# A change to a kernel

A Trainium2 kernel in raw Bass for eight cores. Each change is traced through the code before it is run; then its result is given, and at the end why.

## The inputs

From the reference program:

~~~python
D_MODEL = 1024
BATCH = 16
SEQ = 2048
DEPTH = 2
N_MIXERS = 2
N_HEADS = 16
N_KV_HEADS = 4
HEAD_DIM = 64
GROUP = N_HEADS // N_KV_HEADS
Q_DIM = N_HEADS * HEAD_DIM
KV_DIM = N_KV_HEADS * HEAD_DIM
QKV_DIM = Q_DIM + 2 * KV_DIM
WINDOW = 128
BLOCK = 128
ROPE_THETA = 10000.0
CONV_WIDTH = 3
CONV_DIM = D_MODEL
D_FF = 2816
RMS_EPS = 1e-6
NEG_INF = -1e30
N_ATTN_LAYERS = (DEPTH + 1) // 2
N_CONV_LAYERS = DEPTH // 2
kernel_name = "hybrid_swa_shortconv_encoder"
def setup_inputs(seed: int = 0) -> dict:
    key = jax.random.key(seed)
    ks = jax.random.split(key, 12)
    f32 = jnp.float32
    def dense(k, shape, fan_in):
        return jax.random.normal(k, shape, f32) * fan_in ** -0.5
    return {
        "x": jax.random.normal(ks[0], (BATCH, SEQ, D_MODEL), f32),
        "positions": jnp.arange(SEQ, dtype=jnp.int32),
        "attn_w_qkv": dense(ks[1], (N_ATTN_LAYERS, D_MODEL, QKV_DIM), D_MODEL),
        "attn_sink": 0.5 * jax.random.normal(ks[2], (N_ATTN_LAYERS, N_HEADS), f32),
        "attn_w_o": dense(ks[3], (N_ATTN_LAYERS, Q_DIM, D_MODEL), Q_DIM),
        "conv_w_in": dense(ks[4], (N_CONV_LAYERS, D_MODEL, 3 * CONV_DIM), D_MODEL),
        "conv_w": dense(ks[5], (N_CONV_LAYERS, CONV_WIDTH, CONV_DIM), CONV_WIDTH),
        "conv_w_out": dense(ks[6], (N_CONV_LAYERS, CONV_DIM, D_MODEL), CONV_DIM),
        "norm_gains": 1.0 + 0.05 * jax.random.normal(ks[7], (DEPTH, 4, D_MODEL), f32),
        "ffn_w_gate_up": dense(ks[8], (DEPTH, D_MODEL, 2 * D_FF), D_MODEL),
        "ffn_conv_w": dense(ks[9], (DEPTH, CONV_WIDTH, D_FF), CONV_WIDTH),
        "ffn_w_down": dense(ks[10], (DEPTH, D_FF, D_MODEL), D_FF),
    }
~~~

## The kernel

This version passes the check below. Parts that the changes do not touch are left out, as marked.

~~~python
import contextlib
import math
import numpy as np
import concourse.bass as bass
import concourse.mybir as mybir
from concourse.bass_utils import run_bass_kernel_spmd
from concourse.alu_op_type import AluOpType as ALU
F32 = mybir.dt.float32
BF16 = mybir.dt.bfloat16
I32 = mybir.dt.int32
AF = mybir.ActivationFunctionType
D = 1024
S = 2048
NCH = 8
DFF = 2816
NFF = 22
EPS = 1e-6
PI = math.pi
PI_S = 3.1415925
NTOK = 4096
XW = 516
SKEW = 28.0
C_G = 0
C_CW = 64
C_FCW = 88
C_INVF = 220
C_PM = 222
C_MLO = 350
C_MHI = 478
C_TOT = 606
def push(h, v):
    i = len(h)
    h.append(v)
    while i > 0:
        j = (i - 1) >> 1
        if h[j] <= v:
            break
        h[i] = h[j]
        i = j
    h[i] = v
# ... lines 41 to 58 left out
class Op:
    __slots__ = ("eng", "fn", "dur", "vt", "preds", "dsem", "nbytes", "tab", "idx",
                 "succ", "left", "ready", "tok", "know", "pen", "slack")
    def __init__(self, eng, fn, dur, vt, dsem, nbytes, tab, pen):
        self.pen = pen
        self.eng = eng
        self.fn = fn
        self.dur = dur
        self.vt = vt
        self.dsem = dsem
        self.nbytes = nbytes
        self.tab = tab
        self.preds = set()
class Eng:
    def __init__(self, name, sem, is_pe=False):
        self.name = name
        self.sem = sem
        self.is_pe = is_pe
        self.cnt = 0
        self.known = {}
        self.seq = []
        self.now = {}
        self.later = []
        self.free = 0.0
class DSem:
    def __init__(self, sem):
        self.sem = sem
        self.cnt = 0
        self.prev = None
class Buf:
    __slots__ = ("w", "r", "excl")
    def __init__(self, excl=False):
        self.w = None
        self.r = []
        self.excl = excl
class Item:
    __slots__ = ("ap", "buf", "dsem", "edge", "sw")
    def __init__(self, ap, dsem=None, excl=False):
        self.ap = ap
        self.buf = Buf(excl)
        self.edge = Buf()
        self.dsem = dsem
class Ring:
    def __init__(self, items):
        self.items = items
        self.i = 0
        self.pending = []
        self.after = ()
    def next(self):
        it = self.items[self.i % len(self.items)]
        self.i += 1
        return it
class Banks:
    def __init__(self, items):
        self.idle = list(items)
    def get(self):
        return self.idle.pop(0)
    def put(self, it):
        self.idle.append(it)
class Graph:
    TABLE_LOAD = 1.3
    LAT = 0.1
    LAT_PE = 0.6
    LAT_DMA = 1.5
    def __init__(self, engs):
        self.ops = []
        self.engs = engs
        self.vt = 0.0
        self.slack = 0.0
    def op(self, eng, fn, dur, reads=(), writes=(), dsem=None, nbytes=0, tab=None, after=(), pen=3.0):
        o = Op(eng, fn, dur, self.vt, dsem, nbytes, tab, pen)
        o.idx = len(self.ops)
        o.slack = self.slack
        p = o.preds
        for b in reads:
            if b.w is not None:
                p.add(b.w)
            if b.excl:
                for t in b.r:
                    if t.eng is not eng:
                        p.add(t)
        for b in writes:
            p.update(b.r)
            if b.w is not None:
                p.add(b.w)
        p.update(after)
        if dsem is not None:
            if dsem.prev is not None:
                p.add(dsem.prev)
            dsem.prev = o
        for b in reads:
            b.r.append(o)
        for b in writes:
            b.w = o
            b.r = []
        p.discard(o)
        self.ops.append(o)
        return o
# ... lines 157 to 249 left out
def replay(eng, e):
    for it in eng.seq:
        if it[0] == "w":
            e.wait_ge(it[1], it[2])
        else:
            it[1](e).then_inc(it[2], it[3])
def t_mm(n):
    return max(0.03, n / 2400.0 + 0.0025)
def t_act(n, ptr=False):
    return 0.185 + n / 1200.0 + (0.093 if ptr else 0.0)
def t_dve(n, rate=1):
    return (151 + n / rate) / 960.0
def t_stt(n):
    return (208 + n) / 960.0
def f_mm(out, lhsT, rhs, start, stop):
    return lambda e: e.matmul(out, lhsT=lhsT, rhs=rhs, start=start, stop=stop)
def f_act(out, in_, func, scale=None, bias=None):
    kw = {}
    if scale is not None:
        kw["scale"] = scale
    if bias is not None:
        kw["bias"] = bias
    return lambda e: e.activation(out=out, in_=in_, func=func, **kw)
def f_tt(out, in0, in1, o):
    return lambda e: e.tensor_tensor(out=out, in0=in0, in1=in1, op=o)
def f_ts(out, in0, s1, s2, o0, o1=None):
    if o1 is None:
        return lambda e: e.tensor_scalar(out=out, in0=in0, scalar1=s1, scalar2=None, op0=o0)
    return lambda e: e.tensor_scalar(out=out, in0=in0, scalar1=s1, scalar2=s2, op0=o0, op1=o1)
def f_stt(out, in0, scalar, in1, o0, o1):
    return lambda e: e.scalar_tensor_tensor(out=out, in0=in0, scalar=scalar, in1=in1, op0=o0, op1=o1)
def f_copy(out, in_):
    return lambda e: e.tensor_copy(out=out, in_=in_)
def f_memset(ap, v):
    return lambda e: e.memset(ap, v)
def f_dma(out, in_):
    return lambda e: e.dma_start(out=out, in_=in_)
class Sub:
    def __init__(self, k, t0, t1, col, pool):
        self.k = k
        self.t0 = t0
        self.t1 = t1
        self.col = col
        self.pool = pool
    def win(self, lag):
        a = self.t0 - lag if self.t0 > 0 else 0
        b = self.t1 - lag if self.t1 < NTOK else NTOK
        return a, b
CELLS = (0, 258, XW)
CUT7 = 3842
def cells(a, b):
    return [i for i in range(2) if CELLS[i] < b and a < CELLS[i + 1]]
def build_program():
    nc = bass.Bass("TRN2", target_bir_lowering=False)
    def din(name, shape, dt=F32):
        return nc.dram_tensor(name, list(shape), dt, kind="ExternalInput").ap()
# ... lines 306 to 316 left out
    yT = nc.dram_tensor("yT", [2, D, S], F32, kind="ExternalOutput").ap()
    hd = nc.dram_tensor("hd", [D, NTOK], F32).ap()
    tabd = nc.dram_tensor("tabd", [3, 32, S], F32).ap()
    bqk = nc.dram_tensor("bqk", [10, 128, 1024], BF16).ap()
    bv = nc.dram_tensor("bv", [2, 128, 1024], BF16).ap()
    bo = nc.dram_tensor("bo", [8, 128, 1024], BF16).ap()
    bin_ = nc.dram_tensor("bin", [24, 128, 1024], BF16).ap()
    bout = nc.dram_tensor("bout", [8, 128, 1024], BF16).ap()
    bgu = nc.dram_tensor("bgu", [2, 44, 128, 1024], BF16).ap()
    bd = nc.dram_tensor("bd", [2, 8, 128, DFF], BF16).ap()
    with contextlib.ExitStack() as es:
        E = es.enter_context
        sem = lambda n: E(nc.semaphore(n))
        PE = Eng("pe", sem("s_pe"), is_pe=True)
        ACT = Eng("act", sem("s_act"))
        DVE = Eng("dve", sem("s_dve"))
        POOL = Eng("pool", sem("s_pool"))
        SP = Eng("sp", sem("s_sp"))
# ... lines 335 to 338 left out
        def dsem(n):
            d = DSem(sem(n))
            all_dsems.append(d)
            return d
        def sb(name, shape, dt):
            return E(nc.sbuf_tensor(name, shape, dt))
        def ring(name, n, shape, dt, dma=False):
            return Ring([Item(sb(f"{name}{i}", shape, dt), dsem(f"d_{name}{i}") if dma else None)
                         for i in range(n)])
        class Stream:
            def __init__(self, i):
# ... lines 350 to 352 left out
                self.act = sb(f"act{i}_", [128, NFF, XW], BF16)
                self.gs = ring(f"gs{i}_", 2, [128, XW], F32, True)
                self.yc = ring(f"gc{i}_", 2, [128, 512], F32, True)
                self.hl = Ring([self.gs.items[0], self.yc.items[0], self.gs.items[1], self.yc.items[1]])
                self.w = ring(f"w{i}_", 5, [128, 1024], BF16, True)
                self.sq = ring(f"sq{i}_", 2, [128, 512], BF16)
                self.rs = ring(f"rs{i}_", 1, [128, 512], F32)
# ... lines 360 to 363 left out
                self.st2 = [[dsem(f"d_su{i}_{c}_{p}") for p in range(2)] for c in range(NCH)]
                self.after = ()
                for k, it in enumerate(self.hl.items):
                    it.sw = dsem(f"d_hs{i}_{k}")
            def xcells(self, c, a, b):
                return [self.xB[c][k] for k in cells(a, b)]
            def acells(self, j, a, b):
                return [self.actB[j][k] for k in cells(a, b)]
        streams = [Stream(0), Stream(1)]
        hns = sb("hns", [128, NCH, 512], BF16)
        q_t = [sb(f"q{i}", [128, 2, 2048], BF16) for i in range(2)]
        k_t = [sb(f"k{i}", [128, 2, 512], BF16) for i in range(3)]
        v_t = [sb(f"v{i}", [128, 16, 128], BF16) for i in range(3)]
        cosT = Item(sb("cosT", [128, 512], F32))
        sinT = Item(sb("sinT", [128, 512], F32))
# ... lines 379 to 381 left out
        t2_r = ring("t2", 1, [128, 512], F32)
        pt_r = ring("pt", 6, [128, 512], BF16)
        rec_r = ring("rec", 2, [128, 512], F32)
        xs_r = ring("xs", 2, [128, 512], F32, True)
        wq_r = ring("wq", 3, [128, 1024], BF16, True)
        for i in range(2):
            xs_r.items[i].sw = dsem(f"d_xss{i}")
        for rg in (wq_r, streams[0].w):
            for i, it in enumerate(rg.items):
                it.sw = dsem(f"d_sw{len(rg.items)}_{i}")
        sqs_r = ring("sqs", 2, [128, 512], BF16)
# ... lines 393 to 395 left out
        pm = sb("pm", [128, 128], BF16)
        mlo4 = sb("mlo4", [128, 512], BF16)
        mhi4 = sb("mhi4", [128, 512], BF16)
        zo = sb("zo", [128, 4, 128], BF16)
        es4 = sb("es4", [128, 512], BF16)
        epst = sb("epst", [128, 1], F32)
        sinks = sb("sinks", [1, 16], F32)
# ... lines 403 to 407 left out
        bank = [Item(E(nc.psum_tensor(f"ps{i}", [128, 512], F32)), excl=True) for i in range(8)]
# ... lines 409 to 413 left out
        def hcells(c, a, b):
            return [hdB[c][k] for k in range(len(marks) - 1) if marks[k] < b and a < marks[k + 1]]
        hnsB = [Buf() for _ in range(NCH)]
        qB = [[[Buf() for _ in range(4)] for _ in range(4)] for _ in range(2)]
        kB = [[Buf() for _ in range(2)] for _ in range(3)]
        vB = [[Buf() for _ in range(4)] for _ in range(3)]
        cstB, constB, esB = Buf(), Buf(), Buf()
        tabB = [[Buf() for _ in range(4)] for _ in range(3)]
        cosB, sinB = [Buf() for _ in range(4)], [Buf() for _ in range(4)]
        def gcol(l, j, c):
            return cst[:, C_G + (l * 4 + j) * 8 + c: C_G + (l * 4 + j) * 8 + c + 1]
        castB = {}
        late = [False]
        def dma(dst, src, nb, reads, writes, hw, sw, after=()):
            if late[0]:
                return op(POOL, f_dma(dst, src), 0.55, reads, writes, dsem=sw, nbytes=nb, after=after)
            return op(SP, f_dma(dst, src), 0.4, reads, writes, dsem=hw, nbytes=nb, after=after)
        def load_w(rg, key, dst, src, n):
            for fn in rg.pending:
                fn()
            rg.pending = []
            it = rg.next()
            if key in castB:
                op(SP, f_dma(it.ap[:, 0:n], dst), 0.4, [castB[key]], [it.buf], dsem=it.dsem, nbytes=256 * n)
                return it
            castB[key] = Buf()
            op(POOL, f_dma(it.ap[:, 0:n], src), 0.55, [], [it.buf], dsem=it.sw, nbytes=512 * n, after=rg.after)
            sem_ = cast_sems[len(castB) % 8]
            def keep():
                op(SP, f_dma(dst, it.ap[:, 0:n]), 0.4, [it.buf], [castB[key]], dsem=sem_, nbytes=256 * n,
                   after=it.buf.r[-1:])
            rg.pending.append(keep)
            return it
        def mm(out, lhsT, rhs, first, last, reads, wbuf, n):
            return op(PE, f_mm(out, lhsT, rhs, first, last), t_mm(n), reads, [wbuf])
        def rstd(ss, n, rs):
            op(ACT, f_act(rs.ap[:, 0:n], ss.ap[:, 0:n], AF.Ln, scale=1.0 / D, bias=epst[:, 0:1]),
               t_act(n, True), [ss.buf, constB], [rs.buf], tab="exp")
            op(ACT, f_act(rs.ap[:, 0:n], rs.ap[:, 0:n], AF.Exp, scale=-0.5), t_act(n), [rs.buf], [rs.buf], tab="exp")
        op(SP, f_dma(cst[:, :], cstd[:, :]), 0.4, [], [cstB], dsem=misc[0], nbytes=310000)
        op(SP, f_dma(sinks[0:1, :], sinkd[:, :]), 0.4, [], [esB], dsem=misc[1], nbytes=64)
        op(DVE, f_memset(ones[:, :], 1.0), 0.2, [], [constB])
        op(DVE, f_memset(epst[:, :], EPS), 0.1, [], [constB])
        op(DVE, f_memset(zo[:, :, :], 0.0), 0.6, [], [constB])
        for n in range(4):
            op(DVE, f_memset(zo[32 * n:32 * n + 1, n, 64:128], 1.0), 0.1, [], [constB])
        op(DVE, f_memset(es4[:, :], 0.0), 0.5, [], [constB])
        op(DVE, f_memset(hs[:, :, :], 0.0), 0.2, [], hsB)
        op(DVE, f_copy(pm[:, :], cst[:, C_PM:C_PM + 128]), 0.25, [cstB], [constB])
        for i in range(4):
            op(DVE, f_copy(mlo4[:, i * 128:(i + 1) * 128], cst[:, C_MLO:C_MLO + 128]), 0.25, [cstB], [constB])
            op(DVE, f_copy(mhi4[:, i * 128:(i + 1) * 128], cst[:, C_MHI:C_MHI + 128]), 0.25, [cstB], [constB])
        for i in range(3):
            op(POOL, f_memset(v_t[i][:, :, 64:128], 1.0), 2.0, [], vB[i])
        op(ACT, f_act(es16[0:1, :], sinks[0:1, :], AF.Exp), 0.2, [esB], [esB], tab="exp")
        for n in range(4):
            for gg in range(4):
                h_ = 4 * n + gg
                op(DVE, f_ts(es4[32 * n:32 * n + 1, gg * 128:(gg + 1) * 128], ones[0:1, 0:128],
                             es16[0:1, h_:h_ + 1], None, ALU.mult), 0.25, [esB, constB], [constB])
        def rope_tables():
            gs_i, gc_i = streams[0].gs.items + streams[1].gs.items, streams[0].yc.items
            posi = gs_i[0]
            pos_i = posi.ap[:, 0:512].bitcast(I32)
            ang, uu, ki, a2 = gs_i[1], gs_i[2], gc_i[0], gc_i[1]
            ki_i = ki.ap[:, :].bitcast(I32)
            A, U, A2 = ang.ap[:, 0:512], uu.ap[:, 0:512], a2.ap[:, 0:512]
            outs = [t1_r.items[0], t1_r.items[1], t2_r.items[0]]
            op(SP, f_dma(pos_i, posd[:, :]), 0.4, [], [posi.buf], dsem=misc[2], nbytes=262144)
            op(DVE, f_ts(A, pos_i, cst[:, C_INVF:C_INVF + 1], None, ALU.mult), 0.7, [posi.buf, cstB], [ang.buf])
            for (off, dests) in ((0.0, ((0, 1.0), (1, -1.0))), (PI / 2, ((2, 1.0),))):
                d = t_dve(512, 2)
                op(DVE, f_ts(A2, A, off, None, ALU.add), d, [ang.buf], [a2.buf])
                op(DVE, f_ts(U, A2, 1.0 / (2 * PI), None, ALU.mult), d, [a2.buf], [uu.buf])
                op(DVE, f_copy(ki_i, U), d, [uu.buf], [ki.buf])
                op(DVE, f_copy(U, ki_i), d, [ki.buf], [uu.buf])
                op(DVE, f_stt(A2, U, -2 * PI, A2, ALU.mult, ALU.add), 0.7, [uu.buf, a2.buf], [a2.buf])
                op(DVE, f_ts(U, A2, PI, None, ALU.is_gt), d, [a2.buf], [uu.buf])
                op(DVE, f_stt(A2, U, -2 * PI, A2, ALU.mult, ALU.add), 0.7, [uu.buf, a2.buf], [a2.buf])
                op(DVE, f_ts(U, A2, -PI, None, ALU.is_lt), d, [a2.buf], [uu.buf])
                op(DVE, f_stt(A2, U, 2 * PI, A2, ALU.mult, ALU.add), 0.7, [uu.buf, a2.buf], [a2.buf])
                op(DVE, f_ts(A2, A2, -PI_S, PI_S, ALU.max, ALU.min), d, [a2.buf], [a2.buf])
                for (di, sc) in dests:
                    o = outs[di]
                    op(ACT, f_act(o.ap[:, :], A2, AF.Sin, scale=sc), t_act(512), [a2.buf], [o.buf], tab="sin")
                    for qd in range(4):
                        op(SP, f_dma(tabd[di, :, qd * 512:(qd + 1) * 512], o.ap[32 * qd:32 * qd + 32, :]), 0.4,
                           [o.buf], [tabB[di][qd]], dsem=tab_sems[16 + 4 * di + qd], nbytes=65536)
        def x_src(t, c):
            return xT[t // 4, c * 128:(c + 1) * 128, (t % 4) * 512:(t % 4) * 512 + 512]
        def a_norm(t, pool):
            st = streams[t] if t < 2 else None
            src = []
            def load(c):
                xi = xs_r.next()
                dma(xi.ap[:, :], x_src(t, c), 262144, [], [xi.buf], xi.dsem, xi.sw)
                return xi.ap[:, :], [xi.buf]
            for c in range(NCH):
                if st is not None:
                    xc = st.xcells(c, 0, XW)
                    op(SP, f_dma(st.x[:, c, 0:512], x_src(t, c)), 0.4, [], xc, dsem=st.st[c][0], nbytes=262144)
                    src.append((st.x[:, c, 0:512], xc))
            ss = pool.get()
            for c in range(NCH):
                xa, xb = src[c] if st is not None else load(c)
                sq = sqs_r.next()
                op(ACT, f_act(sq.ap[:, :], xa, AF.Square), t_act(512), xb, [sq.buf])
                mm(ss.ap[:, :], ones[:, :], sq.ap[:, :], c == 0, c == NCH - 1, [sq.buf, constB], ss.buf, 512)
            rs = rss_r.next()
            rstd(ss, 512, rs)
            pool.put(ss)
            for c in range(NCH):
                xa, xb = src[c] if st is not None else load(c)
                op(DVE, f_stt(hns[:, c, :], xa, gcol(0, 0, c), rs.ap[:, :], ALU.mult, ALU.mult),
                   t_stt(512), xb + [rs.buf, cstB], [hnsB[c]])
        def a_tables(t):
            p0 = (t % 4) * 512
            for r in range(4):
                dma(cosT.ap[32 * r:32 * r + 32, :], tabd[2, :, p0:p0 + 512], 65536, [tabB[2][t % 4]], [cosB[r]],
                    tab_sems[r], tab_sems[8 + r])
                dma(sinT.ap[32 * r:32 * r + 32, :], tabd[1 - r % 2, :, p0:p0 + 512], 65536, [tabB[1 - r % 2][t % 4]],
                    [sinB[r]], tab_sems[4 + r], tab_sems[12 + r])
        def load_q(kind, i):
            return load_w(wq_r, (kind, i), (bqk if kind == "qk" else bv)[i], (wqk if kind == "qk" else wv)[i], 1024)
        def a_rope(unit, dst, dst_bufs, pool):
            slot = load_q("qk", unit)
            bk = pool.get()
            for k in range(8):
                mm(bk.ap[:, :], slot.ap[:, k * 128:(k + 1) * 128], hns[:, k, :], k == 0, k == 7,
                   [slot.buf, hnsB[k]], bk.buf, 512)
            qb = qb_r.next()
            op(ACT, f_act(qb.ap[:, :], bk.ap[:, :], AF.Copy), t_act(512), [bk.buf], [qb.buf])
            t1 = t1_r.next()
            op(DVE, f_tt(t1.ap[:, :], bk.ap[:, :], cosT.ap[:, :], ALU.mult), t_dve(512), [bk.buf] + cosB, [t1.buf])
            pool.put(bk)
            sw = pool.get()
            mm(sw.ap[:, :], pm[:, :], qb.ap[:, :], True, True, [qb.buf, constB], sw.buf, 512)
            t2 = t2_r.next()
            op(DVE, f_tt(t2.ap[:, :], sw.ap[:, :], sinT.ap[:, :], ALU.mult), t_dve(512), [sw.buf] + sinB, [t2.buf])
            pool.put(sw)
            op(DVE, f_tt(dst, t1.ap[:, :], t2.ap[:, :], ALU.add), t_dve(512), [t1.buf, t2.buf], dst_bufs)
        def a_kv(t, pool):
            a_tables(t)
            for np_ in range(2):
                a_rope(8 + np_, k_t[t % 3][:, np_, :], [kB[t % 3][np_]], pool)
            w0 = load_q("v", 0)
            w1 = load_q("v", 1)
            for b in range(4):
                bk = pool.get()
                for k in range(8):
                    ws = w0 if k < 4 else w1
                    mm(bk.ap[:, 0:256], hns[:, k, b * 128:(b + 1) * 128], ws.ap[:, (k % 4) * 256:(k % 4) * 256 + 256],
                       k == 0, k == 7, [ws.buf, hnsB[k]], bk.buf, 256)
                op(ACT, f_act(v_t[t % 3][:, 4 * b:4 * b + 4, 0:64],
                              bk.ap[:, 0:256].rearrange("p (n d) -> p n d", d=64), AF.Copy),
                   t_act(256), [bk.buf], [vB[t % 3][b]])
                pool.put(bk)
        def a_q(t, pool):
            for np_ in range(2):
                for gg in range(4):
                    a_rope(np_ * 4 + gg, q_t[t % 2][:, np_, gg * 512:(gg + 1) * 512],
                           [qB[t % 2][2 * np_ + hf][b] for hf in range(2) for b in range(4)], pool)
        def a_att(t, spool, opool, after):
            nb = 16
            for b in range(4):
                i = (t % 4) * 4 + b
                for n in range(4):
                    np_, lo = n // 2, (n % 2) * 64
                    qs = q_t[t % 2][lo:lo + 64, np_, :].rearrange("p (g t) -> p g t", g=4)[:, :, b * 128:(b + 1) * 128]
                    qbuf = qB[t % 2][n][b]
                    pts = []
                    for kb in (i - 1, i, i + 1):
                        if not 0 <= kb < nb:
                            continue
                        tk = (t - t % 4) + kb // 4
                        bk = spool.get()
                        mm(bk.ap[:, :], k_t[tk % 3][lo:lo + 64, np_, (kb % 4) * 128:(kb % 4) * 128 + 128], qs,
                           True, True, [kB[tk % 3][np_], qbuf], bk.buf, 512)
                        pt = pt_r.next()
                        op(ACT, f_act(pt.ap[:, :], bk.ap[:, :], AF.Exp, scale=0.125), t_act(512),
                           [bk.buf], [pt.buf], tab="exp", after=after, pen=15.0)
                        spool.put(bk)
                        if kb != i:
                            mk = mlo4 if kb < i else mhi4
                            op(DVE, f_tt(pt.ap[:, :], pt.ap[:, :], mk[:, :], ALU.mult), t_dve(512, 2),
                               [pt.buf, constB], [pt.buf])
                        pts.append((tk, kb, pt))
                    od = opool.get()
                    for ii, (tk, kb, pt) in enumerate(pts):
                        mm(od.ap[:, :], v_t[tk % 3][:, (kb % 4) * 4 + n, :], pt.ap[:, :], ii == 0, False,
                           [vB[tk % 3][kb % 4], pt.buf], od.buf, 512)
                    mm(od.ap[:, :], zo[:, n, :], es4[:, :], False, True, [constB], od.buf, 512)
                    rc = rec_r.next()
                    op(ACT, f_act(rc.ap[64:128, :], od.ap[64:128, :], AF.Ln), t_act(512), [od.buf], [rc.buf], tab="exp")
                    op(ACT, f_act(rc.ap[64:128, :], rc.ap[64:128, :], AF.Exp, scale=-1.0), t_act(512),
                       [rc.buf], [rc.buf], tab="exp")
                    op(DVE, f_tt(qs, od.ap[0:64, :].rearrange("p (g t) -> p g t", g=4),
                                 rc.ap[64:128, :].rearrange("p (g t) -> p g t", g=4), ALU.mult), t_dve(512),
                       [od.buf, rc.buf], [qbuf])
                    opool.put(od)
        LAG = (0, 1, 2)
        def pre_norm(st, sub, lag, l, gj):
            w0, w1 = sub.win(lag)
            n, c0 = w1 - w0, sub.col
            ss = st.pool.get()
            for c in range(NCH):
                sq = st.sq.next()
                xc = st.xcells(c, c0, c0 + n)
                op(ACT, f_act(sq.ap[:, 0:n], st.x[:, c, c0:c0 + n], AF.Square), t_act(n), xc, [sq.buf])
                mm(ss.ap[:, 0:n], ones[:, :], sq.ap[:, 0:n], c == 0, c == NCH - 1, [sq.buf, constB], ss.buf, n)
            rs = st.rs.next()
            rstd(ss, n, rs)
            st.pool.put(ss)
            for c in range(NCH):
                xc = st.xcells(c, c0, c0 + n)
                op(DVE, f_stt(st.xbf[:, c, 2 * c0 + 1:2 * c0 + 1 + n], st.x[:, c, c0:c0 + n], gcol(l, gj, c),
                              rs.ap[:, 0:n], ALU.mult, ALU.mult), t_stt(n), xc + [rs.buf, cstB], xc)
        def fronts(st, subs, ph):
            lag = LAG[ph]
            for si, sub in enumerate(subs):
                w0, w1 = sub.win(lag)
                n, c0 = w1 - w0, sub.col
                cur = [b for c in range(NCH) for b in st.xcells(c, c0, c0 + n)]
                if w0 > 0:
                    if si == 0:
                        src, rb = hnsave[:, ph, :].rearrange("p (c o) -> p c o", o=1), [hnsaveB[ph]]
                    else:
                        pv = subs[si - 1]
                        pw0, pw1 = pv.win(lag)
                        pn = pw1 - pw0
                        src = st.xbf[:, :, 2 * pv.col + pn:2 * pv.col + pn + 1]
                        rb = [b for c in range(NCH) for b in st.xcells(c, pv.col, pv.col + pn)]
                    op(DVE, f_copy(st.xbf[:, :, 2 * c0:2 * c0 + 1], src), 0.2, rb + cur, [st.frontB[si]])
                if si == len(subs) - 1 and w1 < NTOK:
                    op(DVE, f_copy(hnsave[:, ph, :].rearrange("p (c o) -> p c o", o=1),
                                    st.xbf[:, :, 2 * c0 + n:2 * c0 + n + 1]), 0.3, cur, [hnsaveB[ph]])
        class Geo:
            def __init__(self, st, sub, si, lag):
                self.st = st
                self.w0, self.w1 = sub.win(lag)
                self.a0, self.a1 = sub.win(lag + 1)
                self.n = self.w1 - self.w0
                self.na = self.a1 - self.a0
                self.c0 = sub.col
                self.si = si
                self.sh = self.a0 - self.w0
        def proj(slot, ge, front):
            st = ge.st
            bk = st.pool.get()
            n = ge.na if front else ge.n
            m0 = 2 * ge.c0 + 1 + (ge.sh if front else 0)
            rb = [st.frontB[ge.si]] if front and ge.sh < 0 else []
            for k in range(NCH):
                mm(bk.ap[:, 0:n], slot.ap[:, k * 128:(k + 1) * 128], st.xbf[:, k, m0:m0 + n], k == 0, k == NCH - 1,
                   [slot.buf] + st.xcells(k, ge.c0, ge.c0 + ge.n) + rb, bk.buf, n)
            return bk
        def edge_in(ge, src, hrow):
            op(ACT, f_act(src.ap[:, 0:2], hs[:, hrow, :], AF.Copy), 0.2, [hsB[hrow]], [src.edge])
        def conv3(ge, src, hrow, wcol):
            s, n, na = src.ap, ge.n, ge.na
# ... lines 674 to 677 left out
            b0 = ge.sh + 1
            y = ge.st.yc.next()
            d = y.ap
            rd = [src.buf, src.edge, cstB]
            op(ACT, f_act(d[:, 0:na], s[:, b0 + 1:b0 + 1 + na], AF.Copy, scale=wcol(1)), t_act(na, True), rd, [y.buf])
            def tap(j, lo, hi):
                op(DVE, f_stt(d[:, lo:hi], s[:, b0 + j + lo:b0 + j + hi], wcol(j), d[:, lo:hi], ALU.mult, ALU.add),
                   t_stt(hi - lo), rd + [y.buf], [y.buf])
            e = S - ge.a0
            if 0 < e < na:
# ... lines 688 to 696 left out
        def down(st, subs, ph_lag, l, gj, nk, wsrc, movs, res, dst):
            info = []
            for sub in subs:
                a0, a1 = sub.win(ph_lag)
                info.append((sub, a0, a1 - a0, st.pool.get()))
            for m in range(NCH):
                bks = [st.pool.get() for _ in subs]
                for k0 in range(0, nk, 8):
                    kn = min(8, nk - k0)
                    sl = load_w(st.w, *wsrc(m, k0, kn), kn * 128)
                    for bk, (sub, a0, n, ss) in zip(bks, info):
                        for k in range(k0, k0 + kn):
                            for (lo, hi, mv, mb) in movs(sub, k, a0, n):
                                mm(bk.ap[:, lo:hi], sl.ap[:, (k - k0) * 128:(k - k0) * 128 + 128], mv, k == 0,
                                   k == nk - 1, [sl.buf] + mb, bk.buf, hi - lo)
                    yield kn * t_mm(512)
                for bk, (sub, a0, n, ss) in zip(bks, info):
                    c0 = sub.col
                    xc = st.xcells(m, c0, c0 + n)
                    sq = st.sq.next()
                    op(ACT, f_act(sq.ap[:, 0:n], bk.ap[:, 0:n], AF.Square), t_act(n), [bk.buf], [sq.buf])
                    op(ACT, f_act(st.x[:, m, c0:c0 + n], bk.ap[:, 0:n], AF.Copy, scale=gcol(l, gj, m)),
                       t_act(n, True), [bk.buf, cstB], xc)
                    st.pool.put(bk)
                    g.slack = 1.5 if m < NCH - 1 else 0.0
                    mm(ss.ap[:, 0:n], ones[:, :], sq.ap[:, 0:n], m == 0, m == NCH - 1, [sq.buf, constB], ss.buf, n)
                    g.slack = 0.0
            for si, (sub, a0, n, ss) in enumerate(info):
                c0 = sub.col
                rs = st.rs.next()
                rstd(ss, n, rs)
                st.pool.put(ss)
                for c in range(NCH):
                    hl = st.hl.next()
                    for (dst_ap, src_ap, nb, rb) in res(c, a0, n, hl.ap):
                        dma(dst_ap, src_ap, nb, rb, [hl.buf, hl.edge], hl.dsem, hl.sw, st.after)
                    xv = st.x[:, c, c0:c0 + n]
                    xc = st.xcells(c, c0, c0 + n)
                    op(DVE, f_tt(xv, xv, rs.ap[:, 0:n], ALU.mult), t_dve(n), xc + [rs.buf], xc)
                    op(DVE, f_tt(xv, xv, hl.ap[:, 0:n], ALU.add), t_dve(n), xc + [hl.buf, hl.edge], xc)
                    for (dst_ap, src_ap, nb, wb) in dst(c, a0, n, xv):
                        dma(dst_ap, src_ap, nb, xc, wb, st.st[c][si], st.st2[c][si])
        def split_seq(a0, n):
            if a0 < S < a0 + n:
                return [(a0, S - a0, 0), (S, a0 + n - S, S - a0)]
            return [(a0, n, 0)]
        def res_x(c, a0, n, hap):
            return [(hap[:, o:o + m], xT[a // S, c * 128:(c + 1) * 128, a % S:a % S + m], 512 * m, [])
                    for (a, m, o) in split_seq(a0, n)]
        def res_h(c, a0, n, hap):
            return [(hap[:, 0:n], hd[c * 128:(c + 1) * 128, a0:a0 + n], 512 * n, hcells(c, a0, a0 + n))]
        def dst_h(c, a0, n, xv):
            return [(hd[c * 128:(c + 1) * 128, a0:a0 + n], xv, 512 * n, hcells(c, a0, a0 + n))]
        def dst_y(c, a0, n, xv):
            return [(yT[a // S, c * 128:(c + 1) * 128, a % S:a % S + m], xv[:, o:o + m], 512 * m, [])
                    for (a, m, o) in split_seq(a0, n)]
        silus = {}
        def from_act(st):
            def movs(sub, k, a0, n):
                return [(0, n, st.act[:, k, sub.col:sub.col + n], st.acells(k, sub.col, sub.col + n))]
            return movs
        def ffn(st, t, subs, l):
# ... lines 759 to 763 left out
            yield 8 * t_mm(512)
            ges = [Geo(st, sub, si, lag) for si, sub in enumerate(subs)]
            for j in range(NFF):
                sg = load_w(st.w, ("gu", l, 2 * j), bgu[l, 2 * j], wgu[l, 2 * j], 1024)
                su = load_w(st.w, ("gu", l, 2 * j + 1), bgu[l, 2 * j + 1], wgu[l, 2 * j + 1], 1024)
                for ge in ges:
                    gb = proj(sg, ge, False)
                    gs = st.gs.next()
                    edge_in(ge, gs, l * NFF + j)
                    op(ACT, f_act(gs.ap[:, 2:2 + ge.n], gb.ap[:, 0:ge.n], AF.Copy), t_act(ge.n), [gb.buf], [gs.buf])
                    st.pool.put(gb)
                    ub = proj(su, ge, True)
                    y = conv3(ge, gs, l * NFF + j,
                              lambda jj, j=j: cst[:, C_FCW + (l * 3 + jj) * 22 + j:C_FCW + (l * 3 + jj) * 22 + j + 1])
                    av = st.act[:, j, ge.c0:ge.c0 + ge.na]
                    ab = st.acells(j, ge.c0, ge.c0 + ge.na)
                    silus[t, l] = op(ACT, f_act(av, y.ap[:, 0:ge.na], AF.Silu), t_act(ge.na), [y.buf], ab, tab="silu")
                    op(DVE, f_tt(av, av, ub.ap[:, 0:ge.na], ALU.mult), t_dve(ge.na), ab + [ub.buf], ab)
                    st.pool.put(ub)
                yield 16 * t_mm(512)
            hook(t, "gu", l)
            yield from down(st, subs, lag + 1, l, 3, NFF,
                            lambda m, k0, kn: (("d", l, m, k0), bd[l, m, :, k0 * 128:(k0 + kn) * 128],
                                               wd[l, m, :, k0 * 128:(k0 + kn) * 128]), from_act(st),
                            res_h, dst_h if l == 0 else dst_y)
        def conv_layer(st, t, subs):
# ... lines 790 to 793 left out
            yield 8 * t_mm(512)
            ges = [Geo(st, sub, si, lag) for si, sub in enumerate(subs)]
            xi = 0
            for m in range(8):
# ... lines 798 to 800 left out
                for ge in ges:
                    n = ge.n
                    xb = proj(sx, ge, False)
                    xrow = 8 + 2 * (xi % 3)
                    xi += 1
                    xsv = st.act[:, xrow:xrow + 2, :].rearrange("p a b -> p (a b)").bitcast(F32)[:, 0:n]
                    xsb = st.actB[xrow] + st.actB[xrow + 1]
                    op(ACT, f_act(xsv, xb.ap[:, 0:n], AF.Copy), t_act(n), [xb.buf], xsb)
                    st.pool.put(xb)
                    cb = proj(sc, ge, False)
                    cx = st.gs.next()
                    edge_in(ge, cx, 44 + m)
                    op(DVE, f_tt(cx.ap[:, 2:2 + n], cb.ap[:, 0:n], xsv, ALU.mult), t_dve(n), [cb.buf] + xsb, [cx.buf])
                    st.pool.put(cb)
                    bb = proj(sbt, ge, True)
                    y = conv3(ge, cx, 44 + m, lambda jj, m=m: cst[:, C_CW + jj * 8 + m:C_CW + jj * 8 + m + 1])
                    op(DVE, f_tt(st.act[:, m, ge.c0:ge.c0 + ge.na], y.ap[:, 0:ge.na], bb.ap[:, 0:ge.na], ALU.mult),
                       t_dve(ge.na), [y.buf, bb.buf], st.acells(m, ge.c0, ge.c0 + ge.na))
                    st.pool.put(bb)
                yield 24 * t_mm(512)
            yield from down(st, subs, lag + 1, 1, 1, 8, lambda m, k0, kn: (("out", m), bout[m], wout[m]), from_act(st),
                            res_h, dst_h)
        def wo_movs(sub, k, a0, n):
            t, o = a0 // 512, a0 % 512
            mv = q_t[t % 2][:, k // 4, (k % 4) * 512 + o:(k % 4) * 512 + o + n]
            bufs = [qB[t % 2][2 * (k // 4) + hf][b] for hf in range(2) for b in range(o // 128, (o + n + 127) // 128)]
            return [(0, n, mv, bufs)]
        def stream(st):
            for t in range(st.i, 8, 2):
                if t < 7:
                    subs = [Sub(t, 512 * t, 512 * t + 512, 0, st.pool)]
                else:
                    st.pool.idle.extend(side_pool.idle)
                    subs = [Sub(t, 3584, CUT7, 0, st.pool), Sub(t, CUT7, NTOK, 258, st.pool)]
                yield from down(st, subs, 0, 0, 1, 8, lambda m, k0, kn: (("o", m), bo[m], wo[m]), wo_movs, res_x, dst_h)
                hook(t, "wo", 0)
                yield from ffn(st, t, subs, 0)
                yield from conv_layer(st, t, subs)
                hook(t, "conv", 0)
                late[0] = True
                yield from ffn(st, t, subs, 1)
        def spread(fn, v0, span, slack=0.0):
            i0 = len(g.ops)
            keep = g.vt
            g.slack = slack
            fn()
            g.slack = 0.0
            n = len(g.ops) - i0
            for i in range(n):
                g.ops[i0 + i].vt = v0 + span * i / max(1, n)
            g.vt = keep
        side_pool = Banks(bank[6:8])
        s_pool, o_pool = Banks(bank[6:7]), Banks(bank[7:8])
        def side_qkv1(a):
            if a % 4 == 0:
                a_norm(a, side_pool)
                a_kv(a, side_pool)
            a_q(a, side_pool)
            a_norm(a + 1, side_pool)
            a_kv(a + 1, side_pool)
        def side_qkv2(a):
            a_q(a + 1, side_pool)
            if (a + 1) % 4 != 3:
                a_norm(a + 2, side_pool)
                a_kv(a + 2, side_pool)
        def hook(t, what, l):
            if t >= 6:
                return
            if what == "wo" and t % 2 == 0:
                spread(lambda: side_qkv1(t + 2), g.vt, 160.0, 2.5)
            elif what == "conv" and t % 2 == 0:
                spread(lambda: side_qkv2(t + 2), g.vt, 150.0, 2.5)
            elif what == "gu" and t % 2 == 1:
                last = silus[t, l]
                spread(lambda: a_att(t + 1 + l, s_pool, o_pool, [last]), g.vt, 130.0 if l == 0 else 76.0, 0.0)
        rope_tables()
        first = Banks(bank)
        spread(lambda: (a_norm(0, first), a_kv(0, first), a_q(0, first)), 0.0, 55.0)
        early = [o for o in g.ops if o.eng is DVE][-1:]
        streams[0].w.after = early
        for st in streams:
            st.after = early
        spread(lambda: (a_norm(1, first), a_kv(1, first)), 50.0, 25.0)
        spread(lambda: a_att(0, Banks(bank[0:3]), Banks(bank[3:5]), ()), 55.0, 55.0)
        rest = Banks(bank[5:8])
        spread(lambda: a_q(1, rest), 70.0, 25.0)
        spread(lambda: (a_norm(2, rest), a_kv(2, rest)), 80.0, 30.0)
        spread(lambda: a_att(1, Banks(bank[3:6]), Banks(bank[6:8]), ()), 110.0, 50.0)
        base = 110.0
        streams[0].pool, streams[1].pool = Banks(bank[0:3]), Banks(bank[3:6])
        gens = [stream(streams[0]), stream(streams[1])]
        at = [0.0, SKEW]
        alive = [True, True]
        end0 = 0.0
        while alive[0] or alive[1]:
            i = 1 if not alive[0] or (alive[1] and at[1] < at[0]) else 0
            w = at[i]
            if alive[0]:
                g.vt = base + (w if w < SKEW else 2 * w - SKEW)
            else:
                g.vt = base + 2 * end0 - SKEW + (w - end0)
            c = next(gens[i], None)
            if c is None:
                alive[i] = False
                if i == 0:
                    end0 = w
            else:
                at[i] = w + c
        order = g.schedule()
        g.emit(order)
        toks = [(e_.sem, e_.cnt) for e_ in engs if e_.cnt > 0] + [(d.sem, d.cnt) for d in all_dsems if d.cnt > 0]
        for e_ in engs:
            for (s_, v_) in toks:
                if e_.known.get(s_, 0) < v_:
                    e_.seq.append(("w", s_, v_))
        with nc.Block() as block:
            @block.tensor
            def _(e):
                replay(PE, e)
            @block.scalar
            def _(e):
                replay(ACT, e)
            @block.vector
            def _(e):
                replay(DVE, e)
            @block.gpsimd
            def _(e):
                replay(POOL, e)
            @block.sync
            def _(e):
                replay(SP, e)
    return nc
def _units(W, cols_list):
    K = W.shape[0]
    nk = K // 128
    Wr = W.reshape(nk, 128, W.shape[1])
    out = np.empty((len(cols_list), 128, nk * 128), np.float32)
    for i, ci in enumerate(cols_list):
        out[i] = Wr[:, :, ci].transpose(1, 0, 2).reshape(128, nk * 128)
    return out
def prep_shared(inp):
    f = lambda a: np.asarray(a, dtype=np.float32)
    wqkv = f(inp["attn_w_qkv"])[0]
    ar = np.arange(128)
    a64 = np.arange(64)
    pair = [np.concatenate([((2 * np_) * 4 + gg) * 64 + a64, ((2 * np_ + 1) * 4 + gg) * 64 + a64])
            for np_ in range(2) for gg in range(4)]
    sh = {}
    sh["wqk"] = _units(wqkv, pair + [1024 + np_ * 128 + ar for np_ in range(2)])
    Wr = wqkv.reshape(8, 128, 1536)
    sh["wv"] = np.stack([Wr[4 * u:4 * u + 4, :, 1280:1536].transpose(1, 0, 2).reshape(128, 1024) for u in range(2)])
    wo = f(inp["attn_w_o"])[0][np.concatenate(pair)]
    sh["wo"] = _units(wo, [m * 128 + ar for m in range(8)])
    sh["win"] = _units(f(inp["conv_w_in"])[0], [m * 128 + ar for m in range(24)])
# ... lines 955 to 957 left out
    for j in range(NFF):
        cols.append(j * 128 + ar)
        cols.append(DFF + j * 128 + ar)
    sh["wgu"] = np.stack([_units(gu[l], cols) for l in range(2)])
    wdn = f(inp["ffn_w_down"])
# ... lines 963 to 990 left out
_NC_CACHE = {}
def kernel(**inputs):
# ... lines 993 to 995 left out
    per = x.shape[0] // n_cores
# ... lines 997 to 1000 left out
    for c in range(n_cores):
        m = dict(sh)
        m["xT"] = np.ascontiguousarray(x[c * per:(c + 1) * per].transpose(0, 2, 1))
        in_maps.append(m)
    res = run_bass_kernel_spmd(nc, in_maps, core_ids=list(range(n_cores)))
    out = np.empty_like(x)
# ... lines 1007 to 1010 left out
~~~

## The check

Each version is built for the chip and then run in the instruction-level simulator with its race detector on. The run must end, and the outputs must be finite and agree with the reference within bounds. A version can fail by a data race, a semaphore race, a deadlock, NaN or inf, wrong values, a read of memory that it has not written, or a refusal by the build. The simulator fills memory that was never written with NaN and refuses most reads of bytes that still belong to an earlier tile.

## Change 1, to the kernel above

~~~diff
--- before.py
+++ after.py
@@ -577,40 +577,50 @@
             nb = 16
             for b in range(4):
                 i = (t % 4) * 4 + b
-                for n in range(4):
-                    np_, lo = n // 2, (n % 2) * 64
-                    qs = q_t[t % 2][lo:lo + 64, np_, :].rearrange("p (g t) -> p g t", g=4)[:, :, b * 128:(b + 1) * 128]
-                    qbuf = qB[t % 2][n][b]
+                for np_ in range(2):
                     pts = []
                     for kb in (i - 1, i, i + 1):
                         if not 0 <= kb < nb:
                             continue
                         tk = (t - t % 4) + kb // 4
-                        bk = spool.get()
-                        mm(bk.ap[:, :], k_t[tk % 3][lo:lo + 64, np_, (kb % 4) * 128:(kb % 4) * 128 + 128], qs,
-                           True, True, [kB[tk % 3][np_], qbuf], bk.buf, 512)
-                        pt = pt_r.next()
-                        op(ACT, f_act(pt.ap[:, :], bk.ap[:, :], AF.Exp, scale=0.125), t_act(512),
-                           [bk.buf], [pt.buf], tab="exp", after=after, pen=15.0)
-                        spool.put(bk)
-                        if kb != i:
-                            mk = mlo4 if kb < i else mhi4
-                            op(DVE, f_tt(pt.ap[:, :], pt.ap[:, :], mk[:, :], ALU.mult), t_dve(512, 2),
-                               [pt.buf, constB], [pt.buf])
-                        pts.append((tk, kb, pt))
-                    od = opool.get()
-                    for ii, (tk, kb, pt) in enumerate(pts):
-                        mm(od.ap[:, :], v_t[tk % 3][:, (kb % 4) * 4 + n, :], pt.ap[:, :], ii == 0, False,
-                           [vB[tk % 3][kb % 4], pt.buf], od.buf, 512)
-                    mm(od.ap[:, :], zo[:, n, :], es4[:, :], False, True, [constB], od.buf, 512)
-                    rc = rec_r.next()
-                    op(ACT, f_act(rc.ap[64:128, :], od.ap[64:128, :], AF.Ln), t_act(512), [od.buf], [rc.buf], tab="exp")
-                    op(ACT, f_act(rc.ap[64:128, :], rc.ap[64:128, :], AF.Exp, scale=-1.0), t_act(512),
-                       [rc.buf], [rc.buf], tab="exp")
-                    op(DVE, f_tt(qs, od.ap[0:64, :].rearrange("p (g t) -> p g t", g=4),
-                                 rc.ap[64:128, :].rearrange("p (g t) -> p g t", g=4), ALU.mult), t_dve(512),
-                       [od.buf, rc.buf], [qbuf])
-                    opool.put(od)
+                        pair = [pt_r.next() for _ in range(2)]
+                        for gp in range(2):
+                            bk = spool.get()
+                            for hf in range(2):
+                                lo = hf * 64
+                                qs = q_t[t % 2][lo:lo + 64, np_, :].rearrange("p (g t) -> p g t", g=4)
+                                mm(bk.ap[:, hf * 256:hf * 256 + 256],
+                                   k_t[tk % 3][lo:lo + 64, np_, (kb % 4) * 128:(kb % 4) * 128 + 128],
+                                   qs[:, 2 * gp:2 * gp + 2, b * 128:(b + 1) * 128], True, True,
+                                   [kB[tk % 3][np_], qB[t % 2][2 * np_ + hf][b]], bk.buf, 128)
+                            pt = pair[gp]
+                            op(ACT, f_act(pt.ap[:, :], bk.ap[:, :], AF.Exp, scale=0.125), t_act(512),
+                               [bk.buf], [pt.buf], tab="exp", after=after, pen=15.0)
+                            spool.put(bk)
+                            if kb != i:
+                                mk = mlo4 if kb < i else mhi4
+                                op(DVE, f_tt(pt.ap[:, :], pt.ap[:, :], mk[:, :], ALU.mult), t_dve(512, 2),
+                                   [pt.buf, constB], [pt.buf])
+                        pts.append((tk, kb, pair))
+                    for hf in range(2):
+                        n, lo = 2 * np_ + hf, hf * 64
+                        qs = q_t[t % 2][lo:lo + 64, np_, :].rearrange("p (g t) -> p g t", g=4)[:, :, b * 128:(b + 1) * 128]
+                        qbuf = qB[t % 2][n][b]
+                        od = opool.get()
+                        for ii, (tk, kb, pair) in enumerate(pts):
+                            for gp in range(2):
+                                mm(od.ap[:, gp * 256:gp * 256 + 256], v_t[tk % 3][:, (kb % 4) * 4 + n, :],
+                                   pair[gp].ap[:, hf * 256:hf * 256 + 256], ii == 0 and gp == 0, False,
+                                   [vB[tk % 3][kb % 4], pair[gp].buf], od.buf, 256)
+                        mm(od.ap[:, :], zo[:, n, :], es4[:, :], False, True, [constB], od.buf, 512)
+                        rc = rec_r.next()
+                        op(ACT, f_act(rc.ap[64:128, :], od.ap[64:128, :], AF.Ln), t_act(512), [od.buf], [rc.buf], tab="exp")
+                        op(ACT, f_act(rc.ap[64:128, :], rc.ap[64:128, :], AF.Exp, scale=-1.0), t_act(512),
+                           [rc.buf], [rc.buf], tab="exp")
+                        op(DVE, f_tt(qs, od.ap[0:64, :].rearrange("p (g t) -> p g t", g=4),
+                                     rc.ap[64:128, :].rearrange("p (g t) -> p g t", g=4), ALU.mult), t_dve(512),
+                           [od.buf, rc.buf], [qbuf])
+                        opool.put(od)
         LAG = (0, 1, 2)
         def pre_norm(st, sub, lag, l, gj):
             w0, w1 = sub.win(lag)
~~~

### Trace

1. The diff has one hunk, inside `a_att`, in three parts.
- Loop: `for n in range(4)` becomes `for np_ in range(2)`; two `pt_r` slots (`pair`) are taken per key block.
- Scores: for each `gp`, one `spool` bank `bk` gets two matmuls, `hf` = 0 and 1. Operands start at SBUF partition `lo = hf * 64`, outputs go to columns `hf * 256`, both with start and stop set. One Exp and one mask follow per bank.
- Output: for each `hf`, `od` from `opool` is accumulated in two 256-column halves, with start only when `ii == 0 and gp == 0`. The sink matmul, Ln, Exp and the write to `qs` are unchanged.

2. Shapes. For t=0, b=0, np_=0, kb=0, gp=0, hf=0: lhsT is `k_t[0][0:64, 0, 0:128]` (K=64, M=128). The moving operand `qs[:, 0:2, 0:128]` is 64 x 2 x 128, 256 columns. The output is `bk.ap[:, 0:256]`. For hf=1 the operands lie on partitions 64..127 and the output is `bk.ap[:, 256:512]`. The last trip b=3, gp=1 reads g 2..3, tokens 384..511 of each 512 block, inside the 2048 row. The final argument 128 feeds only `t_mm`, a cost estimate. Each output fits one 2 KiB bank.

3. Layout of `pt`. `pair[gp]` holds [hf0: g=2gp, 2gp+1 | hf1: g=2gp, 2gp+1], 128 columns each. The value matmul writes `od.ap[:, gp*256:...]` from `pair[gp].ap[:, hf*256:...]`, so `od` columns run g=0,1,2,3 for head group n = 2*np_+hf. That matches `es4[..., gg*128:(gg+1)*128]` and the `(g t)` rearrange. `mlo4` and `mhi4` are one 128-column mask repeated four times, so the new column meaning does not disturb them. The value slot `(kb % 4) * 4 + n` follows the same n.

4. Ring `pt_r` has 6 slots. Is a slot handed out again while a reader is still to be traced?
- b=0, t=0: kb in {0, 1}, four slots: 0..3 for np_=0, then 4, 5, 0, 1 for np_=1.
- Middle trip i=5: kb 4, 5, 6, six slots, all distinct.
- i=15: kb 14, 15, four slots.
All readers of one np_ round (both hf) are traced before the next round calls `pt_r.next()`. The new Exp then picks them up through `p.update(b.r)`. Six of six is tight but never exceeded.

5. In-place write to `qs`. The normalised output overwrites `q_t[...][lo:lo+64, np_, ...]` under `qbuf = qB[t % 2][n][b]`. All score matmuls for that n and b, both gp and every kb, list `qB[t % 2][2 * np_ + hf][b]` as a read and are traced before the write. The reads list orders the DVE write behind them. Round np_=1 touches n = 2, 3 only.

6. Written-bits of `od`. Does the gp=1 half accumulate on stale data when its first matmul has start False? The Trainium skill, page "PSUM — Partial Sum Buffer", states that a first matmul clears the bits over the whole 2 KiB bank for the quadrants it writes. A later matmul without the flag overwrites where the bit is clear, and groups on disjoint columns may share a bank this way. Here M=128 covers all four quadrants.
- ii=0, gp=0 clears the bank and writes 0..255.
- ii=0, gp=1 overwrites 256..511.
- ii=1, 2 add, and the sink matmul adds over 0..511.
Every one writes `od.buf`, so `p.add(b.w)` chains them in trace order. All have K=128 from partition 0, the same row tile. This closes.

7. Written-bits of `bk`. The hf=1 matmul has start True and clears the bits of columns 0..255 as well. Only bits are cleared, the hf=0 data stays, and nothing accumulates there afterwards. The Exp reads all 512 columns, both halves written, so the values are right if the two writes are ordered.

8. Are the two writes into `bk` ordered? The hf=0 matmul takes its operands from partitions 0..63, the hf=1 matmul from 64..127. The Trainium skill, page "TensorE: Matmul & The Clock Gate", states that the row tile position comes from the operands' start partition, and that matmuls in distinct row groups run concurrently, a few nanoseconds apart. They start and end in program order, yet overlap in time. The pair here is row tile 0 and row tile 64, both writing the same bank on partitions 0..127, all four quadrants, 256 fp32 columns each. The PSUM page states that different row tiles must not access one bank at the same time, that software has to synchronise them, and that two such writes into one bank and quadrant raise the collision error from four columns up. Disjoint columns do not help, since the unit is bank by quadrant.

9. What stands between them? In `mm`, both list `bk.buf` as the write, so the hf=0 op is a predecessor of the hf=1 op. Whether `emit` turns a PE-to-PE predecessor into a semaphore wait is in the lines left out. The printed lines show `PE = Eng("pe", sem("s_pe"), is_pe=True)`, the only engine so flagged, and the diff adds no wait of its own between the two. The two sit next to each other in the trace with no other engine's op between them, and the estimate `t_mm(128)` for a 256-column matmul is written for halves that overlap. Every accumulation chain, such as the eight matmuls in `proj`, carries the same kind of `b.w` edge, so the edge itself does not single out this pair. On the printed lines the pair has queue order only, which step 8 shows is too weak across row tiles.

10. Did the old code meet this? There each score matmul had the bank to itself. With `s_pool` of one bank, n=0 (row 0) and n=1 (row 64) both wrote bank 6, but the Exp read lay between them: the later matmul depends on that ACT op through `p.update(b.r)`, and the ACT op depends on the earlier matmul. That cross-engine chain still separates gp=0 from gp=1 and one kb from the next. It does not lie between hf=0 and hf=1.

11. Deadlock and space. `spool.get()` and `put` pair up per gp, `opool` per hf, so the single-bank pools never run dry. All edges point to earlier ops in the trace, `after` included. No tensor or semaphore is added.

12. Weighing. Indices, ring slots, written-bits and the `qs` overwrite all close on printed lines. The open fault is the pair of score matmuls from row tiles 0 and 64 into one bank. It is first met in `a_att(0, ...)` at b=0, np_=0, kb=0, gp=0, bank 0, and recurs on every trip. The remaining chance of a pass lies in a wait between the two that the printed lines do not show. The forecast is a PSUM bank conflict, reported as a data race.

Verdict before the run: it fails with a data race (chance of passing: 36 in 100).

### Result

The version failed with a data race.

~~~text
PsumBankConflict: PSUM bank conflict (core 0): PE WRITE(ps2) and the earlier PE WRITE(ps2) both use PSUM bank 2, partitions 0-31, and nothing orders them: the earlier instruction is PE instruction #172 and engine PE is only synchronized with PE instructions through #163. PSUM collision: two Tensor Engine matmuls from different row tiles (stationary operands at SBUF partitions 0 and 64, tiling mode 64x128) write the same PSUM bank quadrant (partitions 0-127 and 0-127) without ordering. The PE array runs different row tiles of one tiling mode concurrently; on trn2 this is NRT error 1004 (PSUM_COLLISION) at 4 or more fp32 columns per matmul and silently wrong sums at 1-2 columns.
Prior Instruction I-281 :  PE Matmult out=[dt.float32@ps2_set:[[512, 128], [1, 256]]] in=[dt.bfloat16@q0_set:[[4096, 64], [512, 2], [1, 128]], dt.bfloat16@k0_set+128:[[1024, 64], [1, 128]]] start_tensor_calc=True stop_tensor_calc=True tile_size=(64, 128) tile_position=(0, 0)  update:S[s_pe]++1
Current Instruction I-282 :  PE Matmult out=[dt.float32@ps2_set+256:[[512, 128], [1, 256]]] in=[dt.bfloat16@q0_set+262144:[[4096, 64], [512, 2], [1, 128]], dt.bfloat16@k0_set+65664:[[1024, 64], [1, 128]]] start_tensor_calc=True stop_tensor_calc=True tile_size=(64, 128) tile_position=(64, 0)  update:S[s_pe]++1
~~~

## Trying a fix

Step 8, with step 9 on the missing wait, already found this: I-281 (row tile 0) and I-282 (row tile 64) write `ps2` at columns 0 and 256, with PE synchronized only through #163. Each `hf` needs its own bank, which the one-bank `s_pool` cannot supply.

~~~diff
--- before.py
+++ after.py
@@ -585,14 +585,13 @@
                         tk = (t - t % 4) + kb // 4
                         pair = [pt_r.next() for _ in range(2)]
-                        for gp in range(2):
-                            bk = spool.get()
-                            for hf in range(2):
-                                lo = hf * 64
-                                qs = q_t[t % 2][lo:lo + 64, np_, :].rearrange("p (g t) -> p g t", g=4)
-                                mm(bk.ap[:, hf * 256:hf * 256 + 256],
-                                   k_t[tk % 3][lo:lo + 64, np_, (kb % 4) * 128:(kb % 4) * 128 + 128],
-                                   qs[:, 2 * gp:2 * gp + 2, b * 128:(b + 1) * 128], True, True,
-                                   [kB[tk % 3][np_], qB[t % 2][2 * np_ + hf][b]], bk.buf, 128)
-                            pt = pair[gp]
+                        bks = [spool.get() for _ in range(2)]
+                        for hf in range(2):
+                            lo = hf * 64
+                            qs = q_t[t % 2][lo:lo + 64, np_, :].rearrange("p (g t) -> p g t", g=4)
+                            mm(bks[hf].ap[:, :],
+                               k_t[tk % 3][lo:lo + 64, np_, (kb % 4) * 128:(kb % 4) * 128 + 128],
+                               qs[:, :, b * 128:(b + 1) * 128], True, True,
+                               [kB[tk % 3][np_], qB[t % 2][2 * np_ + hf][b]], bks[hf].buf, 256)
+                        for bk, pt in zip(bks, pair):
                             op(ACT, f_act(pt.ap[:, :], bk.ap[:, :], AF.Exp, scale=0.125), t_act(512),
                                [bk.buf], [pt.buf], tab="exp", after=after, pen=15.0)
@@ -611,6 +610,6 @@
                             for gp in range(2):
                                 mm(od.ap[:, gp * 256:gp * 256 + 256], v_t[tk % 3][:, (kb % 4) * 4 + n, :],
-                                   pair[gp].ap[:, hf * 256:hf * 256 + 256], ii == 0 and gp == 0, False,
-                                   [vB[tk % 3][kb % 4], pair[gp].buf], od.buf, 256)
+                                   pair[hf].ap[:, gp * 256:gp * 256 + 256], ii == 0 and gp == 0, False,
+                                   [vB[tk % 3][kb % 4], pair[hf].buf], od.buf, 256)
                         mm(od.ap[:, :], zo[:, n, :], es4[:, :], False, True, [constB], od.buf, 512)
                         rc = rec_r.next()
@@ -861,5 +860,5 @@
             g.vt = keep
         side_pool = Banks(bank[6:8])
-        s_pool, o_pool = Banks(bank[6:7]), Banks(bank[7:8])
+        s_pool, o_pool = side_pool, side_pool
         def side_qkv1(a):
             if a % 4 == 0:
~~~

The two row tiles stay adjacent but write different banks, and any reuse of a bank follows an ACT or DVE read. Each `pair[hf]` holds g 0 to 3, which the value halves now index. The new risk is the shared two-bank `side_pool`: scores take two banks and return both before `od` takes one, so it never runs dry, and six `pt_r` slots still suffice. A fault hidden in the value halves is the main doubt, and a pass is likely. Chance of passing: 88 in 100.

The patched version passed the check.

The run confirms that a bank per row tile clears the conflict; the patched version was not run on a chip. The fault is cured, not hidden. Given up are the two heads sharing a bank, the 256-column score matmuls, and separate score and output banks in the hooked attention: both now draw on banks 6 and 7. No run tested the pool hunk alone.

## Why change 1 failed

The rule comes from the Trainium skill, page "PSUM — Partial Sum Buffer": two matmuls from different row tiles of one tiling mode must not write one bank and quadrant without synchronisation. Before the change, the Exp read of `bk` stood between two row tiles on one bank, through `p.update(b.r)`. The fault is real on the chip as well: at 256 columns per matmul the page gives the collision error.

The trace in hindsight. Step 8 decided it, with step 10 showing that no Exp lies between hf=0 and hf=1. Step 12 named kb=0, gp=0, bank 0 as the first place; the reported pair is kb=1, gp=0, bank 2. It followed trace order, while issue order comes from `schedule`, which is left out; why the kb=0 pairs were not reported first is not shown. Step 9 rested on the left-out `emit` and inferred queue order only; the message settles this, since no wait covers the earlier write. Step 6, the two-half accumulation in `od`, was not reached as a verdict in the failing run; the patched version keeps it, indexed by `pair[hf]`, and passes. No second fault showed.

To carry over. When a change packs several matmuls into one PSUM bank, compare the start partitions of their operands: different row tiles of one tiling mode writing the same quadrants need separate banks, or a wait or an explicit drain between them, since disjoint columns and PE queue order do not separate them.
